# A change to a kernel

A Trainium2 kernel in raw Bass. Each change is traced through the code before it is run; then its result is given, and at the end why.

## The inputs

From the reference program:

~~~python
D_MODEL = 1024
BATCH = 1
SEQ = 512
DEPTH = 1
CHUNK = 64
EPS = 1e-6
A_HEADS = 8
A_HEAD_DIM = 64
A_WIDTH = A_HEADS * A_HEAD_DIM
A_LEFT_CHUNKS = 8
A_MAX_REL = 128
B_HEADS = 8
B_KEY_DIM = 64
B_VAL_DIM = 64
B_KWIDTH = B_HEADS * B_KEY_DIM
B_VWIDTH = B_HEADS * B_VAL_DIM
C_HEADS = 8
C_Q_RANK = 256
C_KV_RANK = 128
C_NOPE = 64
C_ROPE = 32
C_V = 64
C_WIDTH = C_HEADS * C_V
C_QBLOCK = 128
ROPE_BASE = 10000.0
N_BRANCH = 3
BRANCH_WIDTH = 512
D_FF = 4 * D_MODEL
IN_SPLIT_SIZES = (A_WIDTH, A_WIDTH, A_WIDTH,
                  B_KWIDTH, B_KWIDTH, B_VWIDTH, B_VWIDTH,
                  C_Q_RANK, C_KV_RANK, C_ROPE,
                  N_BRANCH * D_MODEL)
IN_COLS = sum(IN_SPLIT_SIZES)
DEPTH_2 = 2
HEAD_DIM = 64
N_FOX_HEADS = D_MODEL // (2 * HEAD_DIM)
N_RET_HEADS = D_MODEL // (2 * HEAD_DIM)
FOX_WIDTH = N_FOX_HEADS * HEAD_DIM
RET_WIDTH = N_RET_HEADS * HEAD_DIM
MIX_WIDTH = FOX_WIDTH + RET_WIDTH
D_FF_2 = -(-8 * D_MODEL // (3 * 128)) * 128
CONV_WIDTH = 3
def setup_inputs(seed=0):
    out = dict(first_inputs(seed))
    for name, value in second_inputs(seed + 1).items():
        if name != "x":
            out[name + "_2"] = value
    return out
def setup_inputs(seed=0):
    import zlib
    import numpy as np
    out = dict(_drawn_inputs(seed))
    spreads = {}
    factors = {'rel_bias': 8.766,
     'mla_q_norm_g': 7.885,
     'mla_kv_norm_g': 6.112,
     'forget_bias_2': 25.696,
     'conv_b_2': 8.0,
     'ple_norm_w_2': 5.489,
     'hgrn_norm_g': 6.527}
    for name, (base, spread) in spreads.items():
        noise = np.random.default_rng([zlib.crc32(name.encode()), seed]).standard_normal(out[name].shape)
        drawn = base * np.exp(spread * noise) if base else spread * noise
        out[name] = __import__('jax').numpy.asarray(drawn.astype(out[name].dtype))
    for name, factor in factors.items():
        out[name] = (out[name] * factor).astype(out[name].dtype)
    return out
~~~

## The kernel

This version passes the check below. Parts that the changes do not touch are left out, as marked.

~~~python
import numpy as np
import concourse.bass as bass
from concourse import mybir
F32 = mybir.dt.float32
F32R = mybir.dt.float32r
U32 = mybir.dt.uint32
I32 = mybir.dt.int32
ALU = mybir.AluOpType
ACT = mybir.ActivationFunctionType
AX = mybir.AxisListType
P = 128
T = 512
D = 1024
KD = D // P
TT = T // P
HEADS = 8
PAIRS = HEADS // 2
# ... lines 18 to 21 left out
LAYERS = 2
# ... lines 23 to 31 left out
LOOK = 2
N_A, N_B, N_MA, N_C, N_UP, N_MB, N_MC, N_O, N_FF = 0, 12, 28, 44, 48, 52, 68, 84, 92
# ... lines 34 to 49 stand in the diff
def build(nc, dram, out):
# ... lines 51 to 54 left out
    def alias(name, base, shape, dt=F32, skip=0):
        return nc.alloc_sbuf_tensor_at(name, shape, dt, offset=offset[base] + skip)
    x = sb("x", [P, KD, T])
    act_hi = sb("act_hi", [P, KD, T], F32R)
    act_lo = sb("act_lo", [P, KD, T], F32R)
# ... lines 60 to 62 left out
    y_hi = sb("y_hi", [P, 12, T], F32R)
    y_lo = sb("y_lo", [P, 12, T], F32R)
    wa = sb("wa", [P, 8, T])
    wb = sb("wb", [P, 8, T])
    wv = sb("wv", [P, TT, T])
    qcur = sb("qcur", [P, 2, T])
    kcur = sb("kcur", [P, 2, T])
    vcur = sb("vcur", [P, TT, P])
    probs = sb("probs", [P, 2, T])
    probs_t = sb("probs_t", [P, 2, T])
    tab = sb("tab", [P, 2, T])
# ... lines 74 to 76 left out
    params = sb("params", [P, N_PARAMS])
    cols = sb("cols", [P, 20])
    rstd = sb("rstd", [P, T])
# ... lines 80 to 99 left out
    acc = nc.alloc_psum_tensor("acc", [P, 4, T], F32)
    sc = nc.alloc_psum_tensor("sc", [P, 2, T], F32)
    po = nc.alloc_psum_tensor("po", [P, T], F32)
    pt = nc.alloc_psum_tensor("pt", [P, T], F32)
# ... lines 104 to 112 stand in the diff
            return params[0:rows, first + i:first + i + 1]
        return params[0:rows, bass.ds(i + first, 1)]
    sems, starts = {}, {}
    def S(name, start=0):
        if name not in sems:
            sems[name] = nc.alloc_semaphore(name)
            if start:
                starts[name] = start
        assert starts.get(name, 0) == start, name
        return sems[name]
# ... lines 123 to 127 left out
    lo_done = S("lo_done", 2)
    gemm_done = S("gemm_done", 4)
    acc_free = S("acc_free", 4)
    def high_free(n):
        return n + 1
    def settle(eng):
        eng.sem_inc(passed, 1)
# ... lines 135 to 146 left out
    def panel_done(n):
        return n + 5
    block = nc.Block()
    with block as blk:
        @blk.sync
        def _(sp):
# ... lines 153 to 177 left out
                n = load(dram["w_" + name], 0, n, dram["w_" + name].shape[0])
# ... lines 179 to 185 stand in the diff
                    n = load(src, l * PER_LAYER, n, src.shape[0])
                assert n == N_BLOCK1 + PER_LAYER
            load(dram["w_in1"][0:LOOK], 0, N_PANELS, LOOK)
            sp.wait_ge(lo_done, N_PANELS + LOOK + 2)
        @blk.tensor
        def _(pe):
# ... lines 192 to 196 left out
            def tile_products(dst, slot, unit, width, k_tiles, src, base=0, ready=None, part=None):
                first = ready[2] if ready and len(ready) == 3 else 0
                for k in part or range(k_tiles):
                    if ready and k >= first:
                        pe.wait_ge(ready[0], ready[1] + (k + 1 - first))
                    cut = slice(unit + k * width, unit + (k + 1) * width)
                    last = products(dst, (w_hi[:, slot, cut], w_lo[:, slot, cut]),
# ... lines 204 to 214 stand in the diff
                        for j in range(4):
                            one(layer + i * 4 + (first + j), (first + j) % 4, ready if j == 0 else None)
                for j in range(4 * fours, count):
                    one(layer + (first + j), (first + j) % 4, ready if j == 0 else None)
            def transpose_values(name, pair, bank, src=vstage):
                for t in range(TT):
# ... lines 221 to 234 stand in the diff
                    pe.wait_ge(S("soft_p"), unit0 + (u + 1))
# ... lines 236 to 255 left out
                for qt in range(TT + 1):
# ... lines 257 to 272 left out
                    if qt:
                        transposes(2 * qt - 2)
                        dense()
                        transposes(2 * qt - 1)
# ... lines 277 to 289 stand in the diff
            def head_scores(qt, wide, last):
                kw = (qt + 1) * P
                for hh in range(2):
                    rows, b = (slice(0, wide), hh) if wide else (slice(HD * hh, HD * hh + HD), 0)
                    done = nc.tensor.matmul(sc[:, hh, 0:kw], qcur[rows, b, qt * P:kw], kcur[rows, b, 0:kw],
# ... lines 295 to 311 left out
            def linear_outputs(name, pair, piece):
                pe.wait_ge(S(name + "_st", 1), pair + 2)
                pe.wait_ge(S(name + "_ofree", 1), pair + 1)
                for it in range(TT):
                    for jt in range(it + 1):
                        for hh in range(2):
                            rows = slice(HD * hh, HD * hh + HD)
# ... lines 319 to 328 stand in the diff
            pe.wait_ge(acc_free, N_MA + 4)
            pe.wait_ge(S("soft_y"), PAIRS)
            pe.wait_ge(S("b_qsilu"), PAIRS)
# ... lines 332 to 390 left out
                    last = nc.tensor.matmul(acc[:, first // 2, :], c["ones"], wa[:, 4 + k, :],
                                            start=k == first, stop=k == first + count - 1)
# ... lines 393 to 437 left out
            with pe.Fori(0, 4) as i:
                piece = merge_group(i * 4 + N_MC, 8)
                for j in range(24):
                    if j == 2 * KD:
# ... lines 442 to 457 stand in the diff
                    pe.wait_ge(S("f_aug"), pair * 32 + 32)
                    def rope_r(qt):
                        if qt in (2, 3):
                            j = qt - 2
# ... lines 462 to 468 stand in the diff
                with pe.Fori(0, PAIRS) as p:
# ... lines 470 to 478 left out
                    linear_outputs("r", pair,
                                   lambda hh, jt, it: s_ret[hh][:, s_off[jt] + (it - jt) * P:
# ... lines 481 to 510 stand in the diff
            for k in range(KD):
                act.dma_start(x[:, k, :], dram["x"][:, k, :]).then_inc(x_loaded[k], 16)
            act.dma_start(consts[:, :, :], dram["consts"]).then_inc(S("const_loaded"), 16)
            act.dma_start(masks[:, :, :], dram["masks"]).then_inc(S("const_loaded"), 16)
            act.wait_ge(started, 1)
            def high(half, full, number, width=1024):
                act.wait_ge(raw_loaded[number % 2], (half + number // 2) * 16 + 16)
                act.wait_ge(gemm_done, high_free(full + number))
                nc.scalar.copy(w_hi[:, number % 4, 0:width], raw[:, number % 2, 0:width]).then_inc(hi_done, 1)
            def split_ahead(half, full, first, count, body=None):
                fours = count // 4 if count >= 8 else 0
                if fours:
                    with act.Fori(0, fours) as i:
                        for j in range(4):
                            high(half + i * 2, full + i * 4, first + LOOK + j)
                            if body:
                                body(i * 4 + j, j % 2)
                for j in range(4 * fours, count):
                    high(half, full, first + LOOK + j)
                    if body:
                        body(j, j % 2)
            def high_of_tile(name, k, dst, src):
                act.wait_ge(S(name + "_h"), k + 1)
                nc.scalar.copy(dst, src).then_inc(S(name + "_hi"), 1)
            def ln_exp_table():
                nc.scalar.preload_act_table_set("natural_log_exp_and_others")
            def factor(dst, src, scale, eps):
# ... lines 538 to 562 stand in the diff
                    kw = (u // 2 + 1) * P
                    act.wait_ge(S("soft_max"), unit0 + (u + 1))
                    act.wait_ge(S("soft_t", 2), unit0 + (u + 1))
                    nc.scalar.activation(probs[:, u % 2, 0:kw], sc[:, u % 2, 0:kw], ACT.Exp, bias=neg_max[u % 2],
                                         scale=scale, accum_out=prob_sum[u % 2]).then_inc(S("soft_exp", 2), 1)
# ... lines 568 to 581 left out
            def in_place(func, ready, done, k, tile, **kw):
                act.wait_ge(S(ready), k + 1)
                settle(act)
                nc.scalar.activation(tile, tile, func, **kw).then_inc(S(done), 1)
            ln_exp_table()
# ... lines 587 to 593 stand in the diff
            in_place(ACT.Exp, "b_lb", "b_lbexp", 0, lower)
# ... lines 595 to 597 left out
            act.dma_start(tab[:, :, :], dram["bias"][0]).then_inc(S("a_bias"), 16)
# ... lines 599 to 700 left out
                        act.dma_start(x[:, m, :], dram["x"][:, m, :]).then_inc(S("x_again"), 16)
# ... lines 702 to 724 stand in the diff
                nc.scalar.activation(fl, fl, ACT.Exp)
                act.drain()
                nc.scalar.activation(fl, fl, ACT.Ln, bias=par("one", rows=8)).then_inc(S("f_softplus"), 1)
                act.wait_ge(S("f_cum"), l + 1)
                act.dma_start(cum_dram[0], wb[0:8, 6, :]).then_inc(S("cum_stored"), 16)
# ... lines 730 to 752 left out
                with act.Fori(0, PAIRS) as p:
# ... lines 754 to 768 stand in the diff
                    first = N_BLOCK1 + O_FFN[ch]
                    with act.Fori(0, count // 2) as i:
                        for j in range(4):
                            high(half + i * 2, full + i * 4, first + LOOK + j)
                            if j % 2:
                                act.wait_ge(S("h_conv"), l * FT2 + i * 2 + (done + j // 2 + 1))
                                nc.scalar.activation(probs_t[:, 1, :], probs_t[:, 0, :],
                                                     ACT.Gelu).then_inc(S("h_gelu"), 1)
                                high_of_tile("h", l * FT2 + i * 2 + (done + j // 2), y_hi[:, i * 2 + j // 2, :],
                                             probs[:, 0, :])
# ... lines 779 to 797 stand in the diff
        def _(dve):
# ... lines 799 to 809 left out
            def evacuate(layer, first, count, dst_of, signal=None):
                def one(n, slot, i):
                    dve.wait_ge(gemm_done, panel_done(n))
                    v.tensor_tensor(dst_of(i), acc[:, slot, :], rstd[:, :], ALU.mult).then_inc(acc_free, 1)
                    if signal:
                        dve.drain().then_inc(S(signal), 1)
                each(layer, first, count, one)
            def add_to_x(layer, first, normed=None):
                def one(n, slot, i):
                    dve.wait_ge(gemm_done, panel_done(n))
                    v.tensor_tensor(x[:, i, :], x[:, i, :], acc[:, slot, :], ALU.add).then_inc(acc_free, 1)
                    if normed:
# ... lines 822 to 828 stand in the diff
            def low_of_tile(name, k, src, hi, lo):
# ... lines 830 to 854 stand in the diff
                v.tensor_tensor(y_lo[:, tile, :], src, y_hi[:, tile, :], ALU.subtract).then_inc(S(done), 1)
# ... lines 856 to 863 left out
            def guest(n, slot, dst, signal=None):
                dve.wait_ge(gemm_done, panel_done(n))
                v.tensor_tensor(dst, acc[:, slot, :], rstd[:, :], ALU.mult).then_inc(acc_free, 1)
                dve.drain()
                if signal:
                    dve.nop().then_inc(S(signal), 1)
            def softmax_pair(pair, tile, values=None, work=None, stage_next=None, biased=False):
# ... lines 871 to 904 left out
# ... lines 905 to 911 stand in the diff
# ... lines 912 to 1064 left out
                    v.scalar_tensor_tensor(t, t, par("hgrn_g"), b_stat[p], ALU.mult, ALU.mult)
# ... lines 1066 to 1133 left out
            with dve.Fori(0, 4) as i:
                for b in range(2):
                    guest(i * 4 + (N_MC + b), b, probs[:, b, :], "m_z")
                for b in range(2):
# ... lines 1138 to 1140 left out
                    dve.wait_ge(gemm_done, panel_done(i * 4 + (N_MC + 2 + b)))
                    v.tensor_tensor(term, acc[:, 2 + b, :], term, ALU.mult).then_inc(acc_free, 1)
                    dve.drain()
                    v.tensor_tensor(total, x[:, m, :], term, ALU.add)
# ... lines 1145 to 1151 stand in the diff
                    dve.wait_ge(gemm_done, panel_done(n))
                    v.scalar_tensor_tensor(probs[:, 1, :], acc[:, slot, :], 0.0, rstd[:, :],
                                           ALU.max, ALU.mult).then_inc(acc_free, 1)
                    dve.drain()
# ... lines 1156 to 1172 stand in the diff
                v.memset(wb[0:8, 4, :], 1.0)
# ... lines 1174 to 1232 left out
                def pair_r(p, last):
# ... lines 1234 to 1249 left out
                    dve.nop().then_inc(S("r_o"), 1)
# ... lines 1251 to 1257 stand in the diff
                    v.tensor_tensor(o, o, wb[:, p, :], ALU.mult)
                    dve.drain()
                    v.tensor_tensor(o, o, wb[:, p + 4, :], ALU.mult)
# ... lines 1261 to 1268 stand in the diff
                for ch, tiles in enumerate(CHUNKS2):
                    first = N_BLOCK1 + O_FFN[ch]
                    with dve.Fori(0, tiles // 2) as i:
                        for j in range(2):
# ... lines 1273 to 1291 left out
                            dve.wait_ge(gemm_done, panel_done(n + 1))
                            v.tensor_tensor(probs[:, 0, :], acc[:, (slot + 1) % 4, :], probs_t[:, 1, :],
# ... lines 1294 to 1322 stand in the diff
                pool.sem_inc(sems[name], start)
# ... lines 1324 to 1356 left out
            for n in range(N_C + LOOK, N_MB):
# ... lines 1358 to 1363 stand in the diff
    table = {"ident": k == q, "anti": k + q == P - 1, "ones": np.ones((P, P)), "head_mean": (k // HD == q // HD) / HD}
# ... lines 1365 to 1392 left out
def columns(a, rows=P):
    return np.moveaxis(a.reshape(*a.shape[:-1], -1, rows), -1, 0).reshape(rows, -1)
# ... lines 1395 to 1403 left out
def lay_out(a):
# ... lines 1405 to 1429 left out
        both = np.stack([feature_panels(up[:, :FF2]), feature_panels(up[:, FF2:])], 1)
        wide, narrow, at = [], [], 0
        for tiles in CHUNKS2:
# ... lines 1433 to 1460 left out
    parts = {"one": one, "eps": one * np.float32(EPS), "gn_eps": one * np.float32(GN_EPS), "inv_freq": inv_freq,
# ... lines 1462 to 1468 stand in the diff
    return {n: np.ascontiguousarray(v) for n, v in arrays.items()}
# ... lines 1470 to 1483 left out
~~~

## The check

Each version is built for the chip and then run in the instruction-level simulator with its race detector on. The run must end, and the outputs must be finite and agree with the reference within bounds. A version can fail by a data race, a semaphore race, a deadlock, NaN or inf, wrong values, a read of memory that it has not written, or a refusal by the build. The simulator fills memory that was never written with NaN and refuses most reads of bytes that still belong to an earlier tile. The race detector takes semaphore waits and drains, with what follows from them, as order. Queue order serves between TensorE's matmuls and transposes, except in the row-tile case below; on another engine it does not order a compute instruction's write after an earlier compute instruction's read, whatever the distance. It also counts as data races, when nothing orders them, two engines on one PSUM bank and 32-partition quadrant, reads included; two matmuls from different row tiles of one tiling mode into one bank and quadrant; and two Pool instructions in which different Q7 cores both read or both write the same 16 partitions, the cores being counted from each operand's start partition. A wait on an engine's compute instruction covers its earlier compute instructions. Most reads of SBUF or PSUM bytes last written under another tensor's name are refused, padding included.

## Change 1, to the kernel above

~~~diff
--- before.py
+++ after.py
@@ -34,16 +34,16 @@
 N_BLOCK1 = N_FF + 64
 O_FL, O_F, O_R, O_O = 0, 1, 13, 29
 O_FFN = (37, 61, 85)
-O_GATE, O_PLE = 105, 113
+O_PLE, O_GATE = 105, 108
 PER_LAYER = 116
 N_PANELS = N_BLOCK1 + LAYERS * PER_LAYER
 SEGMENTS1 = ["in1c", "c_qn", "c_qr", "c_kv"]
-SEGMENTS2 = ["in2", "ffn_wide", "ffn_narrow", "ple_gate", "ple_a", "ple_b"]
+SEGMENTS2 = ["in2", "ffn_wide", "ffn_narrow", "ple_a", "ple_b", "ple_gate"]
 CONSTS = ["ident", "anti", "ones", "head_mean", "mask", "rope"]
 N_MASKS = 7
 PARAMS = {}
 for _name, _n in [("one", 1), ("eps", 1), ("gn_eps", 1), ("inv_freq", 1), ("mix_g", KD), ("ffn_g", KD), ("q_g", 2), ("kv_g", 1),
-                  ("hgrn_g", 1), ("lb", PAIRS), ("mid_g", KD), ("final_g", KD), ("attn_w", LAYERS * KD), ("ffn_w", LAYERS * KD),
+                  ("hgrn_g", 1), ("lb", PAIRS), ("mid_g", KD), ("final_g", KD), ("mid_attn", KD), ("attn_w", LAYERS * KD), ("ffn_w", LAYERS * KD),
                   ("ple_w", LAYERS * KD), ("f_bias", LAYERS), ("conv_b", LAYERS * FT2), ("conv_w", LAYERS * FT2 * 3)]:
     PARAMS[_name] = (sum(n for _, n in PARAMS.values()), _n)
 N_PARAMS = sum(n for _, n in PARAMS.values())
@@ -104,9 +104,14 @@
     vstage = qcur[:, 1, :]
     vstage_f, rotated = wb[:, 0, :], wb[:, 1, :]
     mean_bank = [po[:, :], pt[:, :], sc[:, 0, :], sc[:, 1, :]]
+    ret_bank = [pt[:, :], sc[:, 0, :], sc[:, 1, :], po[:, :]]
+    mid_rstd, mid_square = kcur[:, 0, :], kcur[:, 1, :]
+    mid_squares = [tab[:, 0, :], tab[:, 1, :]]
     b_stat = [qcur[:, 0, :], qcur[:, 1, :], kcur[:, 0, :], kcur[:, 1, :]]
     lev_bank = [sc[:, 0, :], sc[:, 1, :], acc[:, 0, :], acc[:, 1, :]]
     cum_dram = nc.dram_tensor("cum_dram", (2, HEADS, T), F32).ap()
+    def attn_tiles(l):
+        return (y_hi, y_lo, 4) if l else (act_hi, act_lo, 0)
     def par(name, i=0, rows=P):
         first = PARAMS[name][0]
         if isinstance(i, int):
@@ -179,7 +184,7 @@
             assert n == N_MB
             load_groups(8, N_MB, 8)
             load(dram["w_rest1"], 0, N_O, 8 + 64)
-            with sp.Fori(0, LAYERS) as l:
+            for l in range(LAYERS):
                 n = N_BLOCK1
                 for name in SEGMENTS2:
                     src = dram["w_" + name][l]
@@ -204,11 +209,11 @@
                                     (src[0][:, base + k, :], src[1][:, base + k, :]), k == 0, k == k_tiles - 1)
                 return last
             act_in, y_in, merged_in = (act_hi, act_lo), (y_hi, y_lo), (merged_hi, merged_lo)
-            def gemm(layer, first, count, k_tiles, src, ready=None):
+            def gemm(layer, first, count, k_tiles, src, ready=None, base=0):
                 def one(n, slot, ready):
                     pe.wait_ge(lo_done, n + 3)
                     pe.wait_ge(acc_free, n + 1)
-                    tile_products(acc[:, slot, :], slot, 0, P, k_tiles, src, 0, ready).then_inc(gemm_done, 1)
+                    tile_products(acc[:, slot, :], slot, 0, P, k_tiles, src, base, ready).then_inc(gemm_done, 1)
                 fours = count // 4 if count >= 8 else 0
                 if fours:
                     with pe.Fori(0, fours) as i:
@@ -221,14 +226,27 @@
                     last = nc.tensor.transpose(bank[:, t * P:(t + 1) * P], src[:, t * P:(t + 1) * P], c["ident"])
                 last.then_inc(S(name + "_vt"), 1)
             def norm(r):
-                if isinstance(r, int) and r == 0:
+                if r == 0:
                     pe.wait_ge(S("const_loaded"), 32)
                 pe.wait_ge(S("norm_total"), r + 1)
-                nc.tensor.matmul(sc[:, 0, :], c["ones"], probs[:, 0, :], start=True, stop=True).then_inc(S("norm_sum"), 1)
-            def normed_gemm(layer, first, count, r, split):
-                gemm(layer, first, 1, KD, act_in, (S("norm_split"), split * 8))
+                last = nc.tensor.matmul(sc[:, 0, :], c["ones"], probs[:, 0, :], start=True, stop=True)
+                if r == 2:
+                    last = nc.tensor.matmul(sc[:, 1, :], c["ones"], probs[:, 1, :], start=True, stop=True)
+                last.then_inc(S("norm_sum"), 1)
+            def first_two(layer, first, r, src, base):
+                for j in range(2):
+                    pe.wait_ge(lo_done, layer + (first + j + 3))
+                    pe.wait_ge(acc_free, layer + (first + j + 1))
+                    tile_products(acc[:, (first + j) % 4, :], (first + j) % 4, 0, P, KD, src, base,
+                                  None if j else (S("norm_split"), r * 8), range(KD - 1))
+                pe.wait_ge(S("norm_split"), r * 8 + KD)
+                for j in range(2):
+                    tile_products(acc[:, (first + j) % 4, :], (first + j) % 4, 0, P, KD, src, base, None,
+                                  range(KD - 1, KD)).then_inc(gemm_done, 1)
+            def normed_gemm(layer, first, count, r, src=act_in, base=0):
+                first_two(layer, first, r, src, base)
                 norm(r)
-                gemm(layer, first + 1, count - 1, KD, act_in)
+                gemm(layer, first + 2, count - 2, KD, src, base=base)
             def softmax_pair(pair, scores_of, guest, shares, values=None, staged=None, src=vstage, rope=None):
                 unit0 = pair * 8
                 def transposes(u):
@@ -277,13 +295,13 @@
                         dense()
                         outputs(qt - 1)
                         dense()
-            def guest_panels(n0, slot0):
+            def guest_panels(n0, slot0, src=act_in, base=0):
                 def piece(i):
                     n, slot, k = n0 + i // KD, (slot0 + i // KD) % 4, i % KD
                     if k == 0:
                         pe.wait_ge(lo_done, n + 3)
                         pe.wait_ge(acc_free, n + 1)
-                    last = tile_products(acc[:, slot, :], slot, 0, P, KD, act_in, part=range(k, k + 1))
+                    last = tile_products(acc[:, slot, :], slot, 0, P, KD, src, base, part=range(k, k + 1))
                     if k == KD - 1:
                         last.then_inc(gemm_done, 1)
                 return piece
@@ -319,10 +337,10 @@
                             last = nc.tensor.matmul(po[rows, it * P:(it + 1) * P], vcur[:, jt, rows],
                                                     piece(hh, jt, it), start=jt == 0, stop=jt == it)
                 last.then_inc(S(name + "_pv"), 1)
-            def head_mean(ready, count, done, p, src):
+            def head_mean(ready, count, done, p, src, bank=mean_bank):
                 pe.wait_ge(S(ready), count)
-                nc.tensor.matmul(mean_bank[p], c["head_mean"], src, start=True, stop=True).then_inc(S(done), 1)
-            normed_gemm(0, N_A, 12, 0, 0)
+                nc.tensor.matmul(bank[p], c["head_mean"], src, start=True, stop=True).then_inc(S(done), 1)
+            normed_gemm(0, N_A, 12, 0)
             with pe.Fori(0, PAIRS) as p:
                 pe.wait_ge(S("soft_stage"), p + 1)
                 softmax_pair(p, scores_a, guest_panels(p * 4 + N_B, N_B), SHARES8, p)
@@ -442,16 +460,17 @@
                         pe.wait_ge(S("soft_y"), 2 * PAIRS)
                     piece(j)
             gemm(0, N_O, 8, KD, merged_in, (S("m_split"), 0))
-            norm(1)
-            with pe.Fori(0, 4) as i:
-                gemm(i * 16, N_FF, 8, KD, act_in, (S("norm_split"), 8))
-                gemm(i * 16, N_FF + 8, 8, KD, y_in, (S("g_split"), i * 8))
-            norm(2)
-            pe.wait_ge(S("const_loaded"), 48)
-            pe.wait_ge(S("mask_rounded"), 3)
-            with pe.Fori(0, LAYERS) as l:
+            normed_gemm(0, N_FF, 8, 1)
+            gemm(0, N_FF + 8, 8, KD, y_in, (S("g_split"), 0))
+            with pe.Fori(0, 3) as i:
+                gemm(i * 16, N_FF + 16, 8, KD, act_in)
+                gemm(i * 16, N_FF + 24, 8, KD, y_in, (S("g_split"), i * 8 + 8))
+            for l in range(LAYERS):
                 layer = l * PER_LAYER
-                normed_gemm(layer, N_BLOCK1 + O_FL, 13, l * 3 + 3, l * 3 + 2)
+                attn_in, attn_base = attn_tiles(l)[0:2], attn_tiles(l)[2]
+                normed_gemm(layer, N_BLOCK1 + O_FL, 13, l * 3 + 2, attn_in, attn_base)
+                pe.wait_ge(S("const_loaded"), 48)
+                pe.wait_ge(S("mask_rounded"), 3)
                 with pe.Fori(0, PAIRS) as p:
                     pair = l * 4 + p
                     pe.wait_ge(S("soft_stage"), pair + 9)
@@ -462,7 +481,8 @@
                             pe.wait_ge(S("r_qk"), pair * 2 + (j + 1))
                             nc.tensor.matmul(acc[:, (O_R + j) % 4, :], c["rope"], wa[:, p + 4 * j, :],
                                              start=True, stop=True).then_inc(S("r_rot"), 1)
-                    softmax_pair(pair + 8, scores_f, guest_panels(layer + p * 4 + (N_BLOCK1 + O_R), O_R), SHARES8,
+                    softmax_pair(pair + 8, scores_f, guest_panels(layer + p * 4 + (N_BLOCK1 + O_R), O_R, attn_in, attn_base),
+                                 SHARES8,
                                  pair + 4, src=vstage_f, rope=rope_r)
                 pe.wait_ge(acc_free, layer + (N_BLOCK1 + O_O + 4))
                 settle(pe)
@@ -481,30 +501,50 @@
                                                                 s_off[jt] + (it - jt + 1) * P])
                 pe.wait_ge(S("r_ofree", 1), l * 4 + 5)
                 settle(pe)
+                def fox_half(j):
+                    slot = (O_O + j) % 4
+                    pe.wait_ge(lo_done, layer + (N_BLOCK1 + O_O + j + 3))
+                    pe.wait_ge(acc_free, layer + (N_BLOCK1 + O_O + j + 1))
+                    tile_products(acc[:, slot, :], slot, 0, P, KD, y_in, part=range(4))
                 for p in range(PAIRS):
-                    head_mean("r_o", l * 4 + (p + 1), "r_mean", p, wa[:, p, :])
+                    head_mean("r_o", l * 4 + (p + 1), "r_mean", p, wa[:, p, :], ret_bank)
+                fox_half(0)
                 for p in range(PAIRS):
-                    head_mean("r_sq", l * 4 + (p + 1), "r_var", p, wb[:, p, :])
-                gemm(layer, N_BLOCK1 + O_O, 8, KD, y_in, (S("r_y"), l * 4, 4))
+                    head_mean("r_sq", l * 4 + (p + 1), "r_var", p, wb[:, p, :], ret_bank)
+                    if p < 3:
+                        fox_half(p + 1)
+                for k in range(4, KD):
+                    pe.wait_ge(S("r_y"), l * 4 + (k - 3))
+                    for j in range(4):
+                        slot = (O_O + j) % 4
+                        last = tile_products(acc[:, slot, :], slot, 0, P, KD, y_in, part=range(k, k + 1))
+                        if k == KD - 1:
+                            last.then_inc(gemm_done, 1)
+                gemm(layer, N_BLOCK1 + O_O + 4, 4, KD, y_in)
                 done = 0
                 for ch, tiles in enumerate(CHUNKS2):
                     first = N_BLOCK1 + O_FFN[ch]
                     if ch == 0:
-                        normed_gemm(layer, first, 2 * tiles, l * 3 + 4, l * 3 + 3)
+                        normed_gemm(layer, first, 2 * tiles, l * 3 + 3)
                     else:
                         gemm(layer, first, 2 * tiles, KD, act_in)
                     gemm(layer, first + 2 * tiles, 8, tiles, y_in, (S("h_split"), l * FT2 + done))
                     done += tiles
-                normed_gemm(layer, N_BLOCK1 + O_GATE, 8, l * 3 + 5, l * 3 + 4)
                 pe.wait_ge(S("e_split"), l * 2 + 2)
-                for q in range(3):
+                for m in range(KD):
+                    q, bank = m // 3, (O_PLE + m) % 4
                     n, slot = layer + (N_BLOCK1 + O_PLE + q), (O_PLE + q) % 4
-                    pe.wait_ge(lo_done, n + 3)
-                    pe.wait_ge(acc_free, n + 4)
-                    for m in range(3 if q < 2 else 2):
-                        last = tile_products(acc[:, m, :], slot, m * 2 * P, P, 2, y_in, 8)
-                    last.then_inc(gemm_done, 1)
-            norm(9)
+                    if m % 3 == 0:
+                        pe.wait_ge(lo_done, n + 3)
+                    if m < 4:
+                        pe.wait_ge(acc_free, layer + (N_BLOCK1 + O_PLE + m + 1))
+                    else:
+                        pe.wait_ge(S("e_free"), l * 8 + (m - 3))
+                    last = tile_products(acc[:, bank, :], slot, (m % 3) * 2 * P, P, 2, y_in, 8)
+                    last.then_inc(gemm_done if m in (2, 5, 7) else S("e_done"), 1)
+                pe.wait_ge(S("e_free"), l * 8 + 8)
+                normed_gemm(layer, N_BLOCK1 + O_GATE, 8, l * 3 + 4)
+            norm(8)
         @blk.scalar
         def _(act):
             act.dma_start(params[:, :], dram["params"]).then_inc(S("param_loaded"), 16)
@@ -538,25 +578,28 @@
                 nc.scalar.activation(dst, src, ACT.Ln, bias=par(eps), scale=scale)
                 act.drain()
                 return nc.scalar.activation(dst, dst, ACT.Exp, scale=-0.5)
-            def norm_tile(r, k, odd, split=None, gains=None, i0=0):
-                if isinstance(r, int) and r == 0:
+            def norm_tile(r, k, odd, gains, i0=0, dst=(act_hi, act_lo, 0)):
+                if r == 0:
                     act.wait_ge(x_loaded[k], 16)
                 else:
                     act.wait_ge(S("norm_x"), (r - 1) * 8 + k + 1)
                     settle(act)
-                if split is not None:
-                    nc.scalar.activation(act_hi[:, k, :], x[:, k, :], ACT.Copy,
-                                         scale=par(gains, i0 + k)).then_inc(S("norm_hi"), 1)
+                nc.scalar.activation(dst[0][:, dst[2] + k, :], x[:, k, :], ACT.Copy,
+                                     scale=par(gains, i0 + k)).then_inc(S("norm_hi"), 1)
                 act.wait_ge(S("norm_added", 2), r * 8 + k + 1)
                 settle(act)
-                nc.scalar.activation(probs_t[:, odd, :], x[:, k, :], ACT.Square).then_inc(S("norm_sq"), 1)
+                last = nc.scalar.activation(probs_t[:, odd, :], x[:, k, :], ACT.Square)
+                if r == 2:
+                    last = nc.scalar.activation(mid_squares[odd], x[:, k, :], ACT.Square, scale=par("mid_g", k))
+                last.then_inc(S("norm_sq"), 1)
             def norm_factor(r):
                 act.wait_ge(S("norm_sum"), r + 1)
                 factor(rstd[:, :], sc[:, 0, :], 1.0 / D, "eps").then_inc(S("norm_rstd"), 1)
-            def norm(r, split=None, gains=None, i0=0):
-                for k in range(KD):
-                    norm_tile(r, k, k % 2, split, gains, i0)
-                norm_factor(r)
+            def mid_factor():
+                act.wait_ge(S("norm_sum"), 3)
+                factor(mid_rstd, sc[:, 0, :], 1.0 / D, "eps").then_inc(S("mid_rstd"), 1)
+                act.wait_ge(S("mid_square"), 1)
+                factor(rstd[:, :], mid_square, 1.0 / D, "eps").then_inc(S("mid_factor"), 1)
             def softmax_pair(pair, guest, work=None, scale=1.0):
                 unit0 = pair * 8
                 def expo(u):
@@ -587,7 +630,9 @@
             high(0, 0, 0)
             high(0, 0, 1)
             act.wait_ge(S("param_loaded"), 16)
-            norm(0, 0, "mix_g")
+            for k in range(KD):
+                norm_tile(0, k, k % 2, "mix_g")
+            norm_factor(0)
             act.wait_ge(S("const_loaded"), 32)
             nc.scalar.copy(consts_r[:, 0, :], c["ident"]).then_inc(S("mask_rounded"), 1)
             nc.scalar.copy(consts_r[:, 1, :], c["mask"]).then_inc(S("mask_rounded"), 1)
@@ -702,23 +747,23 @@
             with act.Fori(0, 4) as i:
                 merge_c(i)
             ln_exp_table()
-            split_ahead(0, 0, N_O, 8, lambda k, odd: norm_tile(1, k, odd, 1, "ffn_g"))
+            split_ahead(0, 0, N_O, 8, lambda k, odd: norm_tile(1, k, odd, "ffn_g"))
             norm_factor(1)
             def hidden_chunk(i, last):
                 with act.Fori(0, 2) as ii:
                     for j in range(4):
                         high(i * 8 + ii * 2, i * 16 + ii * 4, N_FF + LOOK + j)
                         high_of_tile("g", i * 8 + ii * 4 + j, y_hi[:, ii * 4 + j, :], probs[:, 0, :])
-                split_ahead(i * 8, i * 16, N_FF + 8, 8, lambda k, odd: norm_tile(2, k, odd) if last else None)
+                if last:
+                    ln_exp_table()
+                split_ahead(i * 8, i * 16, N_FF + 8, 8, lambda k, odd: norm_tile(2, k, odd, "mid_attn") if last else None)
             each_of_four(act, hidden_chunk)
             act.dma_start(consts[:, 4:6, :], dram["consts2"]).then_inc(S("const_loaded"), 16)
-            norm_factor(2)
+            mid_factor()
             act.wait_ge(S("const_loaded"), 48)
             nc.scalar.copy(consts_r[:, 2, :], c["mask"]).then_inc(S("mask_rounded"), 1)
-            with act.Fori(0, LAYERS) as l:
+            for l in range(LAYERS):
                 half, full = l * (PER_LAYER // 2), l * PER_LAYER
-                ln_exp_table()
-                norm(l * 3 + 3, l * 3 + 2, "attn_w", l * KD)
                 split_ahead(half, full, N_BLOCK1 + O_FL, 3)
                 fl = wb[0:8, 6, :]
                 act.wait_ge(S("f_z"), l + 1)
@@ -754,15 +799,19 @@
                     pair = l * 4 + p
                     act.wait_ge(S("r_st", 1), pair + 1)
                     act.dma_start(tab[:, :, :], dram["decay"][p]).then_inc(S("decay_loaded"), 16)
+                for j in range(2):
+                    high(half, full, N_BLOCK1 + O_O + LOOK + j)
                 for p in range(PAIRS):
                     act.wait_ge(S("r_d"), l * 4 + (p + 1))
                     nc.scalar.activation(wb[:, p, :], wa[:, p, :], ACT.Square).then_inc(S("r_sq"), 1)
                 for p in range(PAIRS):
                     act.wait_ge(S("r_var"), l * 4 + (p + 1))
-                    factor(wb[:, p, :], mean_bank[p], 1.0, "gn_eps").then_inc(S("r_rstd"), 1)
-                split_ahead(half, full, N_BLOCK1 + O_O, 8,
-                            lambda k, odd: norm_tile(l * 3 + 4, k, odd, l * 3 + 3, "ffn_w", l * KD))
-                norm_factor(l * 3 + 4)
+                    factor(wb[:, p, :], ret_bank[p], 1.0, "gn_eps").then_inc(S("r_rstd"), 1)
+                for j in range(KD):
+                    if j > 1:
+                        high(half, full, N_BLOCK1 + O_O + LOOK + j)
+                    norm_tile(l * 3 + 3, j, j % 2, "ffn_w", l * KD)
+                norm_factor(l * 3 + 3)
                 act.dma_start(wv[:, 0:2, :], dram["p"][l]).then_inc(S("e_loaded"), 16)
                 done = 0
                 for ch, count in enumerate(CHUNKS2):
@@ -779,19 +828,35 @@
                     if ch == 2:
                         ln_exp_table()
                     split_ahead(half, full, first + 2 * count, 8, None if ch < 2 else
-                                lambda k, odd: norm_tile(l * 3 + 5, k, odd, l * 3 + 4, "ple_w", l * KD))
+                                lambda k, odd: norm_tile(l * 3 + 4, k, odd, "ple_w", l * KD))
+                    if ch == 0:
+                        act.wait_ge(S("e_loaded"), l * 16 + 16)
+                        for k in range(2):
+                            nc.scalar.copy(y_hi[:, 8 + k, :], wv[:, k, :]).then_inc(S("e_hi"), 1)
                     done += count
+                for m in range(KD):
+                    if m % 3 == 0:
+                        high(half, full, N_BLOCK1 + O_PLE + LOOK + m // 3)
+                    if m in (2, 5, 7):
+                        act.wait_ge(gemm_done, full + panel_done(N_BLOCK1 + O_PLE + m // 3))
+                    else:
+                        act.wait_ge(S("e_done"), l * 5 + (1, 2, 0, 3, 4, 0, 5)[m])
+                    settle(act)
+                    nc.scalar.copy(wa[:, m, :], acc[:, (O_PLE + m) % 4, :]).then_inc(S("e_free"), 1)
+                act.drain().then_inc(acc_free, 3)
+                norm_factor(l * 3 + 4)
+                for j in range(KD):
+                    high(half, full, N_BLOCK1 + O_GATE + LOOK + j)
+                    in_place(ACT.Sigmoid, "e_g", "e_gate", l * 8 + j, wb[:, j, :])
+                    if j == KD - 1:
+                        ln_exp_table()
+                    if l + 1 < LAYERS:
+                        norm_tile(l * 3 + 5, j, j % 2, "attn_w", l * KD + KD, attn_tiles(l + 1))
+                    else:
+                        norm_tile(l * 3 + 5, j, j % 2, "final_g", 0, (wb, None, 0))
                 norm_factor(l * 3 + 5)
-                act.wait_ge(S("e_loaded"), l * 16 + 16)
-                for k in range(2):
-                    nc.scalar.copy(y_hi[:, 8 + k, :], wv[:, k, :]).then_inc(S("e_hi"), 1)
-                split_ahead(half, full, N_BLOCK1 + O_GATE, 8,
-                            lambda j, odd: in_place(ACT.Sigmoid, "e_g", "e_gate", l * 8 + j, wa[:, j, :]))
-                split_ahead(half, full, N_BLOCK1 + O_PLE, 3)
-            ln_exp_table()
-            norm(9)
-            for k in range(KD):
-                act.wait_ge(S("out_ready"), k + 1)
+            for k in (0, 5, 1, 2, 6, 3, 4, 7):
+                act.wait_ge(S("out_ready" if k < 5 else "out_ready_too"), k + 1 if k < 5 else k - 4)
                 act.dma_start(out[k * P:(k + 1) * P, :], wb[:, k, :]).then_inc(S("out_stored"), 16)
             act.wait_ge(S("out_stored"), 16 * KD)
         @blk.vector
@@ -822,7 +887,7 @@
                         dve.drain().then_inc(S("norm_x"), 1)
                         norm_tile(normed[0], i, slot % 2 ^ first % 2, *normed[1:])
                 if normed:
-                    norm_start()
+                    norm_start(normed[0] == 2)
                 each(layer, first, 8, one)
                 if normed:
                     norm_end()
@@ -830,25 +895,22 @@
                 dve.wait_ge(S(name + "_hi"), k + 1)
                 v.tensor_tensor(lo, src, hi, ALU.subtract).then_inc(S(name + "_split"), 1)
                 dve.drain()
-            def norm_start():
-                v.memset(probs[:, 0, :], 0.0)
-                dve.drain()
-            def norm_tile(r, k, odd, split=None, gains=None, i0=0):
-                if split is not None:
-                    dve.wait_ge(S("norm_hi"), split * 8 + k + 1)
-                    v.scalar_tensor_tensor(act_lo[:, k, :], x[:, k, :], par(gains, i0 + k), act_hi[:, k, :],
+            def norm_start(both=False):
+                v.memset(probs[:, 0:2 if both else 1, :], 0.0)
+                dve.drain()
+            def norm_tile(r, k, odd, gains, i0=0, dst=(act_hi, act_lo, 0)):
+                if gains:
+                    dve.wait_ge(S("norm_hi"), r * 8 + k + 1)
+                    hi, lo = (half[:, dst[2] + k, :] for half in dst[0:2])
+                    v.scalar_tensor_tensor(lo, x[:, k, :], par(gains, i0 + k), hi,
                                            ALU.mult, ALU.subtract).then_inc(S("norm_split"), 1)
                 dve.wait_ge(S("norm_sq"), r * 8 + k + 1)
-                v.tensor_tensor(probs[:, 0, :], probs[:, 0, :], probs_t[:, odd, :],
-                                ALU.add).then_inc(S("norm_added", 2), 1)
+                last = v.tensor_tensor(probs[:, 0, :], probs[:, 0, :], probs_t[:, odd, :], ALU.add)
+                if r == 2:
+                    last = v.tensor_tensor(probs[:, 1, :], probs[:, 1, :], mid_squares[odd], ALU.add)
+                last.then_inc(S("norm_added", 2), 1)
             def norm_end():
                 dve.drain().then_inc(S("norm_total"), 1)
-            def norm(r, split=None, gains=None, i0=0):
-                norm_start()
-                for k in range(KD):
-                    norm_tile(r, k, k % 2, split, gains, i0)
-                    dve.drain()
-                norm_end()
             def split_here(src, tile, done):
                 v.tensor_copy(y_hi[:, tile, :], src)
                 dve.drain()
@@ -905,7 +967,13 @@
                 dve.nop().then_inc(S("soft_y"), 1)
             lb = params[:, PARAMS["lb"][0]:PARAMS["lb"][0] + PAIRS]
             v.tensor_tensor(lower, lb, lb, ALU.subtract).then_inc(S("b_lb"), 1)
-            norm(0, 0, "mix_g", 0)
+            norm_start()
+            for k in range(KD):
+                norm_tile(0, k, k % 2, "mix_g")
+                dve.drain()
+            norm_end()
+            gains = [params[:, PARAMS[name][0]:PARAMS[name][0] + KD] for name in ("mid_attn", "mid_g", "attn_w")]
+            v.tensor_tensor(gains[0], gains[1], gains[2], ALU.mult).then_inc(S("mid_attn"), 1)
             dve.wait_ge(S("b_lbexp"), 1)
             v.reciprocal(rest, lower)
             dve.drain()
@@ -1145,7 +1213,7 @@
                     dve.drain().then_inc(S("m_h"), 1)
                     low_of_tile("m", m, total, merged_hi[:, m, :], merged_lo[:, m, :])
             dve.wait_ge(S("x_again"), 16 * KD)
-            add_to_x(0, N_O, (1, 1, "ffn_g", 0))
+            add_to_x(0, N_O, (1, "ffn_g", 0))
             dve.wait_ge(S("norm_rstd"), 2)
             def hidden_chunk(i, last):
                 def relu_squared(n, slot, j):
@@ -1156,17 +1224,20 @@
                     v.tensor_tensor(probs[:, 0, :], probs[:, 1, :], probs[:, 1, :], ALU.mult).then_inc(S("g_h"), 1)
                     low_of_tile("g", i * 8 + j, probs[:, 0, :], y_hi[:, j, :], y_lo[:, j, :])
                 each(i * 16, N_FF, 8, relu_squared)
-                add_to_x(i * 16, N_FF + 8, (2,) if last else None)
+                add_to_x(i * 16, N_FF + 8, (2, "mid_attn") if last else None)
             each_of_four(dve, hidden_chunk)
-            dve.wait_ge(S("norm_rstd"), 3)
+            dve.wait_ge(S("mid_rstd"), 1)
+            v.tensor_tensor(mid_square, mid_rstd, mid_rstd, ALU.mult)
+            dve.drain()
+            v.tensor_tensor(mid_square, mid_square, sc[:, 1, :], ALU.mult).then_inc(S("mid_square"), 1)
             for k in range(KD):
-                v.scalar_tensor_tensor(x[:, k, :], x[:, k, :], par("mid_g", k), rstd[:, :], ALU.mult,
-                                       ALU.mult).then_inc(S("norm_x"), 1)
-            dve.drain()
-            with dve.Fori(0, LAYERS) as l:
+                v.scalar_tensor_tensor(x[:, k, :], x[:, k, :], par("mid_g", k), mid_rstd, ALU.mult, ALU.mult)
+            dve.wait_ge(S("mid_factor"), 1)
+            v.tensor_tensor(rstd[:, :], rstd[:, :], mid_rstd, ALU.mult)
+            dve.drain().then_inc(S("norm_rstd"), 1)
+            for l in range(LAYERS):
                 layer = l * PER_LAYER
-                norm(l * 3 + 3, l * 3 + 2, "attn_w", l * KD)
-                dve.wait_ge(S("norm_rstd"), l * 3 + 4)
+                dve.wait_ge(S("norm_rstd"), l * 3 + 3)
                 dve.wait_ge(gemm_done, panel_done(layer + (N_BLOCK1 + O_FL)))
                 fz, ft, fneg, fone = (wb[0:8, i, :] for i in (5, 6, 7, 4))
                 v.tensor_tensor(fz, acc[0:8, O_FL % 4, :], rstd[0:8, :], ALU.mult).then_inc(acc_free, 1)
@@ -1251,7 +1322,7 @@
                 each_of_four(dve, pair_r)
                 for p in range(PAIRS):
                     dve.wait_ge(S("r_mean"), l * 4 + (p + 1))
-                    v.tensor_tensor(wa[:, p, :], wa[:, p, :], mean_bank[p], ALU.subtract).then_inc(S("r_d"), 1)
+                    v.tensor_tensor(wa[:, p, :], wa[:, p, :], ret_bank[p], ALU.subtract).then_inc(S("r_d"), 1)
                 for p in range(PAIRS):
                     o = wa[:, p, :]
                     dve.wait_ge(S("r_rstd"), l * 4 + (p + 1))
@@ -1261,8 +1332,8 @@
                     dve.drain()
                     split_here(o, p + 4, "r_y")
                     dve.drain()
-                add_to_x(layer, N_BLOCK1 + O_O, (l * 3 + 4, l * 3 + 3, "ffn_w", l * KD))
-                dve.wait_ge(S("norm_rstd"), l * 3 + 5)
+                add_to_x(layer, N_BLOCK1 + O_O, (l * 3 + 3, "ffn_w", l * KD))
+                dve.wait_ge(S("norm_rstd"), l * 3 + 4)
                 settle(dve)
                 v.memset(padded[:, 0:2], 0.0)
                 done = 0
@@ -1294,29 +1365,36 @@
                                             ALU.mult).then_inc(acc_free, 1)
                             dve.drain().then_inc(S("h_h"), 1)
                             low_of_tile("h", tile, probs[:, 0, :], y_hi[:, y_tile, :], y_lo[:, y_tile, :])
-                    add_to_x(layer, first + 2 * tiles, (l * 3 + 5, l * 3 + 4, "ple_w", l * KD) if ch == 2 else None)
+                    add_to_x(layer, first + 2 * tiles, (l * 3 + 4, "ple_w", l * KD) if ch == 2 else None)
+                    if ch == 0:
+                        for k in range(2):
+                            dve.wait_ge(S("e_hi"), l * 2 + (k + 1))
+                            v.tensor_tensor(y_lo[:, 8 + k, :], wv[:, k, :], y_hi[:, 8 + k, :],
+                                            ALU.subtract).then_inc(S("e_split"), 1)
                     done += tiles
-                for k in range(2):
-                    dve.wait_ge(S("e_hi"), l * 2 + (k + 1))
-                    v.tensor_tensor(y_lo[:, 8 + k, :], wv[:, k, :], y_hi[:, 8 + k, :],
-                                    ALU.subtract).then_inc(S("e_split"), 1)
-                dve.wait_ge(S("norm_rstd"), l * 3 + 6)
+                dve.wait_ge(S("norm_rstd"), l * 3 + 5)
                 settle(dve)
-                evacuate(layer, N_BLOCK1 + O_GATE, 8, lambda i: wa[:, i, :], "e_g")
-                dve.wait_ge(S("e_gate"), l * 8 + 8)
-                for q in range(3):
-                    dve.wait_ge(gemm_done, panel_done(layer + (N_BLOCK1 + O_PLE + q)))
-                    w = 3 if q < 2 else 2
-                    gate = wa[:, 3 * q:3 * q + w, :]
-                    v.tensor_tensor(gate, gate, acc[:, 0:w, :], ALU.mult).then_inc(acc_free, 1)
+                dve.wait_ge(S("e_free"), l * 8 + 8)
+                settle(dve)
+                norm_start()
+                for j in range(KD):
+                    n, slot = layer + (N_BLOCK1 + O_GATE + j), (O_GATE + j) % 4
+                    gate = wb[:, j, :]
+                    guest(n, slot, gate, "e_g")
+                    dve.wait_ge(S("e_gate"), l * 8 + (j + 1))
+                    settle(dve)
+                    v.tensor_tensor(gate, gate, wa[:, j, :], ALU.mult)
                     dve.drain()
-                    v.tensor_tensor(x[:, 3 * q:3 * q + w, :], x[:, 3 * q:3 * q + w, :], gate, ALU.add)
-                dve.drain().then_inc(S("norm_x"), 8)
-            norm(9)
-            dve.wait_ge(S("norm_rstd"), 10)
-            for k in range(KD):
-                v.scalar_tensor_tensor(wb[:, k, :], x[:, k, :], par("final_g", k), rstd[:, :],
-                                       ALU.mult, ALU.mult).then_inc(S("out_ready"), 1)
+                    v.tensor_tensor(x[:, j, :], x[:, j, :], gate, ALU.add)
+                    dve.drain().then_inc(S("norm_x"), 1)
+                    if l + 1 < LAYERS:
+                        norm_tile(l * 3 + 5, j, j % 2, "attn_w", l * KD + KD, attn_tiles(l + 1))
+                    else:
+                        norm_tile(l * 3 + 5, j, j % 2, None)
+                norm_end()
+            dve.wait_ge(S("norm_rstd"), 9)
+            for k in range(5):
+                v.tensor_tensor(wb[:, k, :], wb[:, k, :], rstd[:, :], ALU.mult).then_inc(S("out_ready"), 1)
         @blk.gpsimd
         def _(pool):
             for name, start in starts.items():
@@ -1358,6 +1436,9 @@
                 low(n, n % 4, 1024 if n <= N_UP else 512)
             lows(N_MB, N_O - N_MB, (1024, 1024, 512, 512))
             lows(N_O, N_PANELS + LOOK - N_O)
+            pool.wait_ge(S("norm_rstd"), 9)
+            for k in range(5, KD):
+                nc.gpsimd.tensor_tensor(wb[:, k, :], wb[:, k, :], rstd[:, :], ALU.mult).then_inc(S("out_ready_too"), 1)
 def constant_arrays():
     i = np.arange(P)
     k, q = i[:, None], i[None, :]
@@ -1462,7 +1543,7 @@
              "mix_g": columns(f(a["norm_mix_g"])), "ffn_g": columns(f(a["norm_ffn_g"])),
              "q_g": columns(f(a["mla_q_norm_g"])), "kv_g": columns(f(a["mla_kv_norm_g"])),
              "hgrn_g": cat([f(a["hgrn_norm_g"])[0]] * 2)[:, None], "lb": columns(f(a["hgrn_lb_logits"])),
-             "mid_g": columns(f(a["final_norm_g"])), "final_g": columns(f(a["final_norm_w_2"])), "attn_w": columns(f(a["attn_norm_w_2"])),
+             "mid_g": columns(f(a["final_norm_g"])), "final_g": columns(f(a["final_norm_w_2"])), "mid_attn": np.zeros((P, KD), np.float32), "attn_w": columns(f(a["attn_norm_w_2"])),
              "ffn_w": columns(f(a["ffn_norm_w_2"])), "ple_w": columns(f(a["ple_norm_w_2"])), "f_bias": bias8,
              "conv_b": columns(f(a["conv_b_2"])), "conv_w": conv_w}
     arrays["params"] = cat([parts[n] for n in PARAMS], 1)
~~~

### Trace

1. Hunks in order.
   - Panel order becomes `O_PLE, O_GATE = 105, 108`; `params` gains 8 columns `mid_attn`.
   - New views: `ret_bank`, `mid_rstd`/`mid_square` (`kcur`), `mid_squares` (`tab`), `attn_tiles`.
   - The SP layer loop is unrolled in Python.
   - PE: `gemm` gets `base`; `norm` gets a second product when r is 2; `first_two`; `fox_half`; PLE before gate with `e_done`/`e_free`.
   - ACT: `norm_tile` takes `dst`; `mid_factor`; copies of PLE products into `wa`; `acc_free` += 3; sigmoid on `wb`; output stores over two semaphores.
   - DVE: the `mid_attn` product, the mid scaling, a gate loop with norm r = l*3+5, and five final products.
   - Pool: three final products. Host: zeros for `mid_attn`.

2. Norm numbering. Rounds are 0, 1, 2, then per layer 3, 4, 5 and 6, 7, 8. `norm_x` is raised 8 times in each of rounds 1, 2, 3, 4, 5. Round 3 waits (3-1)*8+k+1 = 17+k, and the O_O `add_to_x` raises 17..24 now that the mid step no longer raises it. Round 5, tile 0 waits 33, the first rise of the gate loop. `norm_rstd`: ACT gives 1 and 2, DVE's drain gives 3, ACT gives 4..9. DVE waits 3, 4, 5, then 6, 7, 8, then 9. The counts agree. The DVE increment at 3 follows `mid_factor`, and ACT's 4 needs layer 0 work by DVE, so the two cannot swap.

3. `first_two` for round 0: j=0 waits `norm_split` 1..7 over `range(KD - 1)`, j=1 needs none, then 8 is awaited and k=7 closes both banks with stop. The flag `k == 0` starts each bank once. Could panel first+1 lack weights? It needs `lo_done` first+4, from start 2, so panels 0..first+1. `high(0,0,0)` and `high(0,0,1)` precede round 0. For O_FFN[0]=37, the O_O loop splits up to 29+2+7 = 38. For O_FL, the last FFN chunk splits up to 157. Present each time. The rest has `first + 2, count - 2`: 10, 11, 14 or 6 panels, slots `(first + j) % 4`, matching.

4. Mid fusion. ACT writes `act_hi` = x·mid_attn and squares both x and x·mid_g. DVE sums them in `probs` 0 and 1, zeroed by `norm_start(normed[0] == 2)`. PE writes banks `sc` 0 and 1. ACT's `mid_rstd` comes from bank 0; DVE forms mid_rstd²·`sc[:, 1, :]`, which ACT turns into the second factor after `mid_square`. The product with `mid_rstd` is the right total for x·g·w. Is `mid_square` read by DVE before its first write lands? `dve.drain()` stands between. ACT reads bank 0 and DVE reads bank 1 only. Does DVE scaling x race with ACT's squares? DVE has waited `mid_rstd`, issued after all of them on ACT; a wait on a compute instruction covers that engine's earlier compute instructions.

5. Is `mid_attn` in `params` written before its readers? DVE writes it after round 0; nobody waits on its own semaphore, but ACT's read in round 2 follows waits on many later DVE instructions, such as `norm_x`. DVE's own read is many drains later. The host zeros only hold the place. The write uses attn_w's first KD columns, which are layer 0.

6. Act tiles reused? Round 2 writes `act_hi[k]` during the last `add_to_x`, when the eight `act_in` panels of that chunk are finished, since `norm_x` follows `gemm_done` of the second eight. Round 5 in layer 0 writes `y_hi`/`y_lo` 4..11 while gate products read `act_in`. Tiles 8 and 9 were read by PLE; ACT waited panel 107's `gemm_done` before that. In layer 1, `fox` tiles 0..3 are disjoint from 4..11, and `split_here(o, p + 4)` comes after all 29 attention panels are freed by `pe.wait_ge(acc_free, layer + (N_BLOCK1 + O_O + 4))`. The aliases in the omitted lines could lie over y; that cannot be judged.

7. Retention tail. `ret_bank` puts p=3 in `po`, written after `r_ofree` reaches l*4+5. `fox_half(j)` needs `lo_done` up to panel O_O+3. ACT has split up to O_O+1 and now issues `high` for O_O+2 and O_O+3 before the squares; they wait for panels O_O-2 and O_O-1, guests already done. No cycle arises. For k=4..7, `r_y` l*4+1..4; `gemm_done` rises on j=0..3 at k=7. Then ACT j=2 splits O_O+4 once O_O is done, and `norm_tile` 0 and 1 before it need only panels O_O and O_O+1. At j=4, tile 4 needs panel O_O+4, split at j=2. Closed. `r_var` p overwrites bank p after `r_d` p, through `r_sq`.

8. PLE. Chunk sizes are 8, 8, 6, so h tiles stop at 7 and tiles 8, 9 are free for `e_hi` after chunk 0. Banks for m=0..7 are 1,2,3,0,1,2,3,0. For m=3 `acc_free` must be 109 (relative), which is 4 + 105, all DVE evacuations. For m=4, `e_free` 1 frees bank 1; m=7 needs `e_free` 4. `e_done` rises at m=0,1,3,4,6 and ACT expects 1,2,3,4,5. `gemm_done` rises at m=2,5,7 for panels 105..107. `high` at m=0,3,6 takes 107, 108, 109, waiting for 103, 104, 105; panel 105 ends at m=2. No stall.

9. Semaphore race on `acc_free`, raised by both DVE and ACT? PE's m=3 wait of 109 comes first, ACT's +3 follows m=7, and DVE's next increment follows `gemm_done` 108, which follows PE's wait for 110, satisfiable only with ACT's +3. Gate panel 108 waits 109, already met before +3, but `e_free` l*8+8 protects the banks. Every value has one set of increments. Closed.

10. Gate loop. j=0: `guest` evacuates panel 108 into `wb[0]`, drain, nop raises `e_g`; ACT first needs `high` 110, waiting for panel 106. j=2 needs panel 108 done; j=7 splits 117, waiting for 113. PE panel 110 needs the `high` at j=0. Sigmoid raises `e_gate`, DVE multiplies by `wa`, drains, adds to x, drains into `norm_x`. `probs[0]` is zeroed after `norm_rstd` l*3+5, hence after PE's read. The sum's next addition comes after a guest drain. In layer 1, ACT overwrites `wb[j]` with x·final_g only after `norm_x`, so the gate's read is over. DVE passes `None` and skips `norm_hi`; nobody waits on the missing `norm_split`.

11. End. PE `norm(8)` gives `norm_rstd` 9. DVE multiplies 0..4, Pool 5..7, disjoint tiles; Pool operands are SBUF and legal, and each Q7 core keeps its own partitions. Stores wait 1..5 and 1..3 on separate semaphores, each with one source.

12. Tables: `ln_exp_table()` precedes `mid_factor`, and it is reloaded after the last Sigmoid before `norm_factor`. Removing it at the layer top leaves the same set active. Growth in SBUF is 32 bytes; the total cannot be formed from the lines.

13. No fault follows from the printed lines. The riskiest access is PE's rewriting of `acc` after ACT's copies into `wa`, closed by `pe.wait_ge(S("e_free"), l * 8 + (m - 3))` and the `e_free` wait of 8 before the gate. What remains is the unseen aliasing of y tiles. The forecast is a pass.

Verdict before the run: it passes the check (chance of passing: 81 in 100).

### Result

The version passed the check. It also gave the right result on a Trainium2 chip.

## Why change 1 passed

A near version failed with a data race:

~~~text
RaceCondition: Single-core race (core 0)
WRITE(act_hi) without proper synchronization with prior op READ(act_hi) which is PE instruction #7211, but this WRITE is only synchronized with PE instructions through #7208.
Prior Instruction I-4570 :  PE Matmult out=[dt.float32@acc_set+1024:[[2048, 128], [1, 512]]] in=[dt.float32r@act_hi_set:[[4096, 128], [1, 512]], dt.float32r@w_lo_set+2048:[[4096, 128], [1, 128]]] start_tensor_calc=False stop_tensor_calc=False tile_size=(128, 128) tile_position=(0, 0) 
[cut]
~~~

From that version to this one (the hunks that bear on the fault; 8 others are left out):

~~~diff
--- before.py
+++ after.py
@@ -111,4 +111,6 @@
     lev_bank = [sc[:, 0, :], sc[:, 1, :], acc[:, 0, :], acc[:, 1, :]]
     cum_dram = nc.dram_tensor("cum_dram", (2, HEADS, T), F32).ap()
+    def attn_tiles(l):
+        return (y_hi, y_lo, 4) if l else (act_hi, act_lo, 0)
     def par(name, i=0, rows=P):
         first = PARAMS[name][0]
@@ -224,26 +226,26 @@
                     last = nc.tensor.transpose(bank[:, t * P:(t + 1) * P], src[:, t * P:(t + 1) * P], c["ident"])
                 last.then_inc(S(name + "_vt"), 1)
-            def norm(r, both=False):
-                if isinstance(r, int) and r == 0:
+            def norm(r):
+                if r == 0:
                     pe.wait_ge(S("const_loaded"), 32)
                 pe.wait_ge(S("norm_total"), r + 1)
                 last = nc.tensor.matmul(sc[:, 0, :], c["ones"], probs[:, 0, :], start=True, stop=True)
-                if both:
+                if r == 2:
                     last = nc.tensor.matmul(sc[:, 1, :], c["ones"], probs[:, 1, :], start=True, stop=True)
                 last.then_inc(S("norm_sum"), 1)
-            def first_two(layer, first, r):
+            def first_two(layer, first, r, src, base):
                 for j in range(2):
                     pe.wait_ge(lo_done, layer + (first + j + 3))
                     pe.wait_ge(acc_free, layer + (first + j + 1))
-                    tile_products(acc[:, (first + j) % 4, :], (first + j) % 4, 0, P, KD, act_in, 0,
+                    tile_products(acc[:, (first + j) % 4, :], (first + j) % 4, 0, P, KD, src, base,
                                   None if j else (S("norm_split"), r * 8), range(KD - 1))
                 pe.wait_ge(S("norm_split"), r * 8 + KD)
                 for j in range(2):
-                    tile_products(acc[:, (first + j) % 4, :], (first + j) % 4, 0, P, KD, act_in, 0, None,
+                    tile_products(acc[:, (first + j) % 4, :], (first + j) % 4, 0, P, KD, src, base, None,
                                   range(KD - 1, KD)).then_inc(gemm_done, 1)
-            def normed_gemm(layer, first, count, r, both=False):
-                first_two(layer, first, r)
-                norm(r, both)
-                gemm(layer, first + 2, count - 2, KD, act_in)
+            def normed_gemm(layer, first, count, r, src=act_in, base=0):
+                first_two(layer, first, r, src, base)
+                norm(r)
+                gemm(layer, first + 2, count - 2, KD, src, base=base)
             def softmax_pair(pair, scores_of, guest, shares, values=None, staged=None, src=vstage, rope=None):
                 unit0 = pair * 8
@@ -464,7 +466,8 @@
                 gemm(i * 16, N_FF + 16, 8, KD, act_in)
                 gemm(i * 16, N_FF + 24, 8, KD, y_in, (S("g_split"), i * 8 + 8))
-            with pe.Fori(0, LAYERS) as l:
+            for l in range(LAYERS):
                 layer = l * PER_LAYER
-                normed_gemm(layer, N_BLOCK1 + O_FL, 13, l * 3 + 2, True)
+                attn_in, attn_base = attn_tiles(l)[0:2], attn_tiles(l)[2]
+                normed_gemm(layer, N_BLOCK1 + O_FL, 13, l * 3 + 2, attn_in, attn_base)
                 pe.wait_ge(S("const_loaded"), 48)
                 pe.wait_ge(S("mask_rounded"), 3)
@@ -479,5 +482,6 @@
                             nc.tensor.matmul(acc[:, (O_R + j) % 4, :], c["rope"], wa[:, p + 4 * j, :],
                                              start=True, stop=True).then_inc(S("r_rot"), 1)
-                    softmax_pair(pair + 8, scores_f, guest_panels(layer + p * 4 + (N_BLOCK1 + O_R), O_R), SHARES8,
+                    softmax_pair(pair + 8, scores_f, guest_panels(layer + p * 4 + (N_BLOCK1 + O_R), O_R, attn_in, attn_base),
+                                 SHARES8,
                                  pair + 4, src=vstage_f, rope=rope_r)
                 pe.wait_ge(acc_free, layer + (N_BLOCK1 + O_O + 4))
@@ -575,16 +579,16 @@
                 act.drain()
                 return nc.scalar.activation(dst, dst, ACT.Exp, scale=-0.5)
-            def norm_tile(r, k, odd, gains, i0=0):
-                if isinstance(r, int) and r == 0:
+            def norm_tile(r, k, odd, gains, i0=0, dst=(act_hi, act_lo, 0)):
+                if r == 0:
                     act.wait_ge(x_loaded[k], 16)
                 else:
                     act.wait_ge(S("norm_x"), (r - 1) * 8 + k + 1)
                     settle(act)
-                nc.scalar.activation(act_hi[:, k, :], x[:, k, :], ACT.Copy,
+                nc.scalar.activation(dst[0][:, dst[2] + k, :], x[:, k, :], ACT.Copy,
                                      scale=par(gains, i0 + k)).then_inc(S("norm_hi"), 1)
                 act.wait_ge(S("norm_added", 2), r * 8 + k + 1)
                 settle(act)
                 last = nc.scalar.activation(probs_t[:, odd, :], x[:, k, :], ACT.Square)
-                if isinstance(r, int) and r == 2:
+                if r == 2:
                     last = nc.scalar.activation(mid_squares[odd], x[:, k, :], ACT.Square, scale=par("mid_g", k))
                 last.then_inc(S("norm_sq"), 1)
@@ -847,8 +851,11 @@
                     if j == KD - 1:
                         ln_exp_table()
-                    norm_tile(l * 3 + 5, j, j % 2, "attn_w", l * KD + KD)
+                    if l + 1 < LAYERS:
+                        norm_tile(l * 3 + 5, j, j % 2, "attn_w", l * KD + KD, attn_tiles(l + 1))
+                    else:
+                        norm_tile(l * 3 + 5, j, j % 2, "final_g", 0, (wb, None, 0))
                 norm_factor(l * 3 + 5)
-            for k in range(KD):
-                act.wait_ge(S("out_ready"), k + 1)
+            for k in (0, 5, 1, 2, 6, 3, 4, 7):
+                act.wait_ge(S("out_ready" if k < 5 else "out_ready_too"), k + 1 if k < 5 else k - 4)
                 act.dma_start(out[k * P:(k + 1) * P, :], wb[:, k, :]).then_inc(S("out_stored"), 16)
             act.wait_ge(S("out_stored"), 16 * KD)
@@ -892,11 +899,13 @@
                 v.memset(probs[:, 0:2 if both else 1, :], 0.0)
                 dve.drain()
-            def norm_tile(r, k, odd, gains, i0=0):
-                dve.wait_ge(S("norm_hi"), r * 8 + k + 1)
-                v.scalar_tensor_tensor(act_lo[:, k, :], x[:, k, :], par(gains, i0 + k), act_hi[:, k, :],
-                                       ALU.mult, ALU.subtract).then_inc(S("norm_split"), 1)
+            def norm_tile(r, k, odd, gains, i0=0, dst=(act_hi, act_lo, 0)):
+                if gains:
+                    dve.wait_ge(S("norm_hi"), r * 8 + k + 1)
+                    hi, lo = (half[:, dst[2] + k, :] for half in dst[0:2])
+                    v.scalar_tensor_tensor(lo, x[:, k, :], par(gains, i0 + k), hi,
+                                           ALU.mult, ALU.subtract).then_inc(S("norm_split"), 1)
                 dve.wait_ge(S("norm_sq"), r * 8 + k + 1)
                 last = v.tensor_tensor(probs[:, 0, :], probs[:, 0, :], probs_t[:, odd, :], ALU.add)
-                if isinstance(r, int) and r == 2:
+                if r == 2:
                     last = v.tensor_tensor(probs[:, 1, :], probs[:, 1, :], mid_squares[odd], ALU.add)
                 last.then_inc(S("norm_added", 2), 1)
@@ -1379,10 +1388,12 @@
                     v.tensor_tensor(x[:, j, :], x[:, j, :], gate, ALU.add)
                     dve.drain().then_inc(S("norm_x"), 1)
-                    norm_tile(l * 3 + 5, j, j % 2, "attn_w", l * KD + KD)
+                    if l + 1 < LAYERS:
+                        norm_tile(l * 3 + 5, j, j % 2, "attn_w", l * KD + KD, attn_tiles(l + 1))
+                    else:
+                        norm_tile(l * 3 + 5, j, j % 2, None)
                 norm_end()
             dve.wait_ge(S("norm_rstd"), 9)
-            for k in range(KD):
-                v.scalar_tensor_tensor(wb[:, k, :], x[:, k, :], par("final_g", k), rstd[:, :],
-                                       ALU.mult, ALU.mult).then_inc(S("out_ready"), 1)
+            for k in range(5):
+                v.tensor_tensor(wb[:, k, :], wb[:, k, :], rstd[:, :], ALU.mult).then_inc(S("out_ready"), 1)
         @blk.gpsimd
         def _(pool):
~~~

The fragile place is the gate loop. `in_place(ACT.Sigmoid, ...)` is followed by `norm_tile(l * 3 + 5, j, ...)`, which writes split tile j as soon as x tile j is final. At j=0, ACT is ordered only after gate panels 108 and 109 and the norm product, yet panels 110 to 115 still read all eight tiles of `act_hi`.

The near version called `norm_tile(l * 3 + 5, j, j % 2, "attn_w", l * KD + KD)`, so the write went to `act_hi`. Its message names a PE read at the start of `act_hi`, into the third `acc` bank, with `w_lo_set+2048`. That fits k=0 of panel 110 (slot 110 % 4 = 2). The write was ordered only through #7208, not #7211. The rule is the message's: a write needs synchronization with the earlier read on another engine.

Here `attn_tiles(1)` sends layer 0's output to `y_hi`/`y_lo` tiles 4 to 11. The down products have finished with them, and PLE's reads of tiles 8 and 9 are covered by ACT's wait on panel 107. PE follows with `attn_in, attn_base`. After layer 1 the output is `wb`, written once `norm_x` shows the gate's read done. The kernel before change 1 wrote the attention split only in `norm(...)` at the layer top, which for layer 1 came after `norm_x` had followed the last PLE panel; its `norm(9)` before the output passed no `split` and wrote no `act_hi` tile.

The trace in hindsight. The forecast was right. Step 6 decided it: round 5 writes "`y_hi`/`y_lo` 4..11 while gate products read `act_in`", with the tile 8 and 9 reads closed by panel 107. Step 10 closed the `wb` case. The counts recomputed in steps 2, 3, 7, 8, 9 and 10 agree with the code. Step 13 ranked the `acc` reuse as riskiest, while the near run broke at the tiles of step 6. Steps 6 and 13 left open the aliases over y in the left-out lines; the pass settles that for the simulator and the run on the chip gave the right result. Step 12's unformed space total is settled by the build.

To carry over. When the split of the next norm is moved into a loop that evacuates a matmul's panels, check that its destination is not the operand that the remaining panels of that same matmul still read, and that the buffer chosen instead has no reader left.
